# A change to a kernel

A Trainium2 kernel in raw Bass. Each change is traced through the code before it is run; then its result is given, and at the end why.

## The inputs

From the reference program:

~~~python
D_MODEL = 1024
BATCH = 1
SEQ = 256
DEPTH = 2
MEM_LEN = 256
RNN_WIDTH = D_MODEL
RNN_BLOCKS = 4
RNN_BLOCK = RNN_WIDTH // RNN_BLOCKS
CONV_WIDTH = 4
LRU_C = 8.0
HEAD_DIM = 64
N_Q_HEADS = D_MODEL // HEAD_DIM
N_KV_HEADS = 2
GROUP = N_Q_HEADS // N_KV_HEADS
ATTN_WIDTH = N_Q_HEADS * HEAD_DIM
KV_WIDTH = N_KV_HEADS * HEAD_DIM
WINDOW = 128
BLOCK = 128
ROPE_THETA = 500000.0
ROT_DIM = HEAD_DIM // 4
IN_COLS = 2 * RNN_WIDTH + ATTN_WIDTH + 2 * KV_WIDTH + 2 * D_MODEL
CROSS_HEADS = 4
CROSS_HEAD_DIM = D_MODEL // CROSS_HEADS
CROSS_WIDTH = CROSS_HEADS * CROSS_HEAD_DIM
D_FF = -(-8 * D_MODEL // (3 * 256)) * 256
LN_EPS = 1e-5
DEEPNORM_ALPHA = (2 * DEPTH) ** 0.25
DEEPNORM_BETA = (8 * DEPTH) ** -0.25
NEG_INF = -1e30
DEPTH_2 = 1
GRID_W = 64
CTX_LEN = 256
MIX_W = D_MODEL
NA_HEADS = 8
NA_HEAD_DIM = 64
NA_W = NA_HEADS * NA_HEAD_DIM
NA_KH = 8
NA_KW = 16
SGU_GROUPS = 8
SGU_W = MIX_W - NA_W
SGU_GROUP_DIM = SGU_W // SGU_GROUPS
SGU_CHUNK = 128
N_GROUPS = 4
def setup_inputs(seed=0):
    out = dict(first_inputs(seed))
    for name, value in second_inputs(seed + 1).items():
        if name != "x":
            out[name + "_2"] = value
    return out
def setup_inputs(seed=0):
    import zlib
    import numpy as np
    out = dict(_drawn_inputs(seed))
    spreads = {}
    factors = {'conv_b': 6.834,
     'b_rg': 42.13,
     'b_ig': 28.933,
     'sinks': 8.0,
     'q_gain_2': 8.0,
     'k_gain_2': 8.0,
     'rpb_2': 8.0,
     'sgu_ln_2': 200.0,
     'sgu_b_2': 200.0,
     'out_gain_2': 70.4,
     'rg_b_2': 200.0,
     're_b_2': 200.0,
     'rg_w_2': 5.676,
     're_w_2': 6.408,
     'w1_2': 4.788,
     'w3_2': 4.336,
     'w2_2': 4.396}
    for name, (base, spread) in spreads.items():
        noise = np.random.default_rng([zlib.crc32(name.encode()), seed]).standard_normal(out[name].shape)
        drawn = base * np.exp(spread * noise) if base else spread * noise
        out[name] = __import__('jax').numpy.asarray(drawn.astype(out[name].dtype))
    for name, factor in factors.items():
        out[name] = (out[name] * factor).astype(out[name].dtype)
    return out
~~~

## The kernel

This version passes the check below. Parts that the changes do not touch are left out, as marked.

~~~python
from contextlib import ExitStack
import numpy as np
import concourse.bass as bass
from concourse import mybir
F = mybir.dt.float32
R = mybir.dt.float32r
ALU = mybir.AluOpType
ACT = mybir.ActivationFunctionType
AX = mybir.AxisListType
S = 256
D = 1024
DEPTH = 2
# ... lines 13 to 23 left out
def stream_plan():
# ... lines 25 to 28 left out
    def mlp(a, a2, b, l, n, split):
# ... lines 30 to 33 left out
        def down(c):
            e, j = (l, c) if split is None else (c // split, c % split)
            plan.append((b, e, j * 256, 256, ((0, 1024),)))
# ... lines 37 to 48 left out
    for l in range(DEPTH):
        for c in range(6):
            wide("w_in", l, c * 512)
        plan.append(("w_in", l, 0, 1024, ((3072, 256),)))
        plan.append(("w_rg", l, 0, 1024, ((0, 256),)))
        plan.append(("w_ig", l, 0, 1024, ((0, 256),)))
# ... lines 55 to 76 left out
    for c in range(2):
        wide("w_out_2", 0, c * 512)
# ... lines 79 to 82 left out
class Queue:
    def __init__(self, sem):
        self.sem, self.n, self.items, self.seen = sem, 0, [], {}
    def wait(self, tokens):
        for t in tokens:
# ... lines 88 to 93 left out
            if self.seen.get(id(sem), 0) < value:
                self.seen[id(sem)] = value
                self.items.append(lambda e, sem=sem, value=value: e.wait_ge(sem, value))
    def put(self, fn, waits, inc=True):
        self.wait(waits)
        if inc:
            self.n += 1
            sem = self.sem
            self.items.append(lambda e: fn(e).then_inc(sem, 1))
            return (sem, self.n)
        self.items.append(fn)
# ... lines 105 to 107 left out
def build(nc, ins, outs):
    ctx = ExitStack()
    with ctx:
# ... lines 111 to 117 left out
        h = sb("h", [128, 2, D])
        P0 = [sb(f"P0{k}", [128, 8, S], R) for k in "hl"]
        P1 = [sb(f"P1{k}", [128, 8, S], R) for k in "hl"]
        memT = sb("memT", [128, 8, S])
        arena = sb("arena", [128, 6144])
        lnb = sb("lnb", [128, 2, D])
# ... lines 124 to 141 left out
        PE, AC, VE, GP = (Queue(sem(n)) for n in ("s_pe", "s_act", "s_dve", "s_pool"))
# ... lines 143 to 145 left out
        def arr(off, *shape):
            n = 1
            for x in shape:
                n *= x
            v = tail[:, off - 6144:off - 6144 + n] if off >= 6144 else arena[:, off:off + n]
            if len(shape) == 2:
                v = v.rearrange("p (a b) -> p a b", a=shape[0])
            if len(shape) == 3:
                v = v.rearrange("p (a b c) -> p a b c", a=shape[0], b=shape[1])
            return v
# ... lines 156 to 160 left out
        def act(out, in_, func, *w, bias=0.0, scale=1.0, acc=None):
            if acc is None:
                return AC.put(lambda e: e.activation(out, in_, func, bias=bias, scale=scale), w)
            return AC.put(lambda e: e.activation(out, in_, func, bias=bias, scale=scale, accum_out=acc), w)
# ... lines 165 to 185 left out
        def load(dst, src, *w, s=None):
            q = sem(s)
            SP.wait(w)
            SP.items.append(lambda e: e.dma_start(dst, src).then_inc(q, 16))
# ... lines 190 to 200 left out
        def split(pair, src, *w, free=None, mul=None):
            hi, lo = pair
            a = act(hi, src, ACT.Copy, list(w), free, scale=1.0 if mul is None else mul)
# ... lines 204 to 211 left out
        for n, u in enumerate(plan):
            if u[0] not in WHOLE:
                split_no[n] = len(order)
                order.append(n)
# ... lines 216 to 224 left out
        def emit_dma():
            while state["dma"] < NU:
# ... lines 227 to 231 left out
                SP.items.append(lambda e, n=n: e.dma_start(raw[:, n % RAW, :], ins["ws"][n])
                                .then_inc(s_raw[n % RAW], 16))
        def split_half():
# ... lines 235 to 238 left out
            if n not in slot_of:
                j = used.index(min(used, key=lambda x: -1 if x is None else x))
                free = state["start"] if used[j] is None else spl_free[used[j]]
                if used[j] is not None and free is None:
                    return False
                used[j] = i
                slot_of[n] = (j, free)
            j, free = slot_of[n]
            f = state["half"]
            c = slice(f * 1024, (f + 1) * 1024)
            tok = split([x[:, c] for x in slots[j]], raw[:, n % RAW, c], here(n), free=free)
# ... lines 250 to 261 left out
        def feed(k):
            for _ in range(k):
                split_half()
# ... lines 265 to 281 left out
        side = []
        def tick():
            state["n"] += 1
            if state["n"] % state["pace"] == 0 and side and next(side[0], "end") == "end":
                side.pop(0)
            if state["slow"]:
                feed(1)
        def finish_side():
            while side:
                if next(side[0], "end") == "end":
                    side.pop(0)
# ... lines 293 to 297 left out
        SP.items.append(lambda e: e.dma_start(raw[:, 0, :], ins["ws"][0]).then_inc(s_raw[0], 16))
# ... lines 299 to 313 left out
        def to_fm(src, t, ks, dst, *w, free=None, scale=None, shift=None, mul=None, tb=(7, 6), tmp=None):
            tok = []
            for g in range(0, len(ks), 4):
                i = (g // 4) % 2
                b = tb[(g // 4) % len(tb)]
                bank = banks[b]
                for j in range(4):
                    k = ks[g + j]
                    p = tr(bank[:, j * 128:(j + 1) * 128], src[:, k * 128:(k + 1) * 128],
                           c_ident, list(w), bankfree[b], inc=(j == 3))
                ps = bank[:, :].rearrange("p (a b) -> p a b", a=4)
                k = ks[g]
                ix = (slice(None), slice(k, k + 4), slice(t * 128, (t + 1) * 128))
                if not isinstance(dst, list):
                    v = copy_by(g // 4, dst[ix], ps, p, free)
                    bankfree[b] = [v]
                elif scale is None:
                    v = split(part(dst, *ix), ps, p, free=free, mul=mul)
                    bankfree[b] = [v]
                else:
                    q = tmp[:, i * 512:(i + 1) * 512].rearrange("p (a b) -> p a b", a=4)
                    for j in range(4):
                        s_, b_ = scale[:, k + j:k + j + 1], (0.0 if shift is None else shift[:, k + j:k + j + 1])
                        if g:
                            m = ts(q[:, j, :], ps[:, j, :], s_, b_, ALU.mult, ALU.add, p, free, fm_tmp[i])
                        else:
                            m = act(q[:, j, :], ps[:, j, :], ACT.Identity, p, free, fm_tmp[i], scale=s_, bias=b_)
                    bankfree[b] = [m]
                    v = split(part(dst, *ix), q, m, free=free)
                    fm_tmp[i] = v
                tok.append([v])
            return tok, p
        def gemm_tm(name, srcs, bank_of, evac, cols=512, by_src=False):
            per = 2048 // cols
            units = [take(name, per) for _ in range(8 // per)]
            last = len(units) - 1
            for ui, i in ([(u, i) for i in range(len(srcs)) for u in range(last + 1)] if by_src else
                          [(u, i) for u in range(last + 1) for i in range(len(srcs))]):
                n, w, tok = units[ui]
                x, t, ready = srcs[i]
                b = bank_of(i)
                for kk in range(per):
                    k = ui * per + kk
                    m = mm3(banks[b][:, 0:cols], part(x, slice(None), k, slice(t * 128, (t + 1) * 128)),
                            part(w, slice(None), kk), k == 0, k == 7, tok,
                            ready[0] if k < 4 and len(ready) == 2 else ready,
                            bankfree[b] if k == 0 else None, inc=(kk == per - 1))
                if ui == last:
                    bankfree[b] = evac(i, banks[b], m)
                if i == len(srcs) - 1:
                    release(n, m)
                tick()
# ... lines 366 to 385 left out
        L = {"lnb": None, "P1": None, "h": [[c_h[0]], [c_h[1]]]}
        def load_ln(l, which):
            return [load(lnb[:, i, :], rows_of(ins[f"ln{which}_{k}"], D, l * D), L["lnb"], s=f"d_{k}{l}{which}")
                    for i, k in enumerate("gb")]
        def ln_half(rs, t, n, bank, m):
            x = h[:, t, n * 512:(n + 1) * 512]
            r = stt(x, x, ALPHA, bank[:, :], ALU.mult, ALU.add, m, L["h"][t])
# ... lines 393 to 404 left out
        def normalise(l, which, rs, gb, out, free, fm=True):
# ... lines 406 to 408 left out
            for t in range(2 if fm else 0):
                tok, turned[t] = to_fm(h[:, t, :], t, range(8), P0, rs[t], free=free, scale=vec[:, vo:vo + 8],
                                       shift=vec[:, vo + 8:vo + 16], tmp=arr(A_Q, 1024))
                out["t"].append(tok)
                yield
            for t in range(2):
# ... lines 415 to 417 left out
                L["h"][t] = [v]
                L["lnb"] = v
                yield
        cs = smv(640, 16)
        c_cs = act(cs, cs, ACT.Silu, c_cond)
        cols = smv(560, 64)
        A = {"row": None, "turn": []}
# ... lines 425 to 427 left out
        def turn_row():
            while A["turn"]:
                A["turn"].pop()()
# ... lines 431 to 443 left out
        def ada_cols(c, b=4, b2=5):
            a = ada_row(b)
            pump()
            def turn():
                for j in range(4):
                    m = tr(banks[b2][:, 2 * j:2 * j + 2], row[:, j * 128:(j + 1) * 128], a, c_ident, bankfree[b2],
                           inc=(j == 3))
                A["row"] = m
                ps = banks[b2][:, 0:8].rearrange("p (a b) -> p a b", a=4)
                o = 4 * c if c < 4 else 32 + 4 * (c - 6)
                bb = b_ada[:, 4 * c:4 * c + 4]
                v = tt(cols[:, o:o + 4], ps[:, :, 0], bb, ALU.add, m, c_vec)
                if c < 4:
                    v = tt(cols[:, 16 + o:20 + o], ps[:, :, 1], bb, ALU.add, m)
                bankfree[b2] = [v]
                A[c] = v
            A["turn"].append(turn)
        A_XC, A_RA, A_I, A_T, A_G = 0, 2048, 4096, 6144, 8192
        A_GATE = 10240
        A_Q = 14336
        V_CW, V_CB, V_RG, V_IG, V_LAM = 0, 32, 40, 48, 56
        def softplus_setup():
# ... lines 466 to 471 left out
            a = act(y, y, ACT.Exp, a, scale=-1.0)
# ... lines 473 to 485 left out
        def mem_setup():
            M = {}
            toks = []
            for t in range(2):
                tok, p = to_fm(ctm[:, t, :], t, range(8), memT, c_mem, tb=(5, 4))
                toks.append(tok)
                yield
            L["memT"], L["lnb"] = toks, p
        def mixer(l, ready, phase):
            vo = l * NVEC
            xc, ra, gi, tn, gg = (arr(o, 8, 256) for o in (A_XC, A_RA, A_I, A_T, A_G))
            sg = arr(A_GATE, 2, 2, D)
            qkv = arr(A_Q, 2, 1280)
            C = {}
            conv = [None] * 8
            def xr_evac(c):
                def evac(j, ps, m):
# ... lines 503 to 506 left out
                    for f in (f0, f0 + 1):
                        a = act(xc[:, f, :], ps[:, f - f0, :], ACT.Identity, m, phase, c_vec, scale=w(3, f),
                                bias=vec[:, vo + V_CB + f:vo + V_CB + f + 1])
                    for f in (f0, f0 + 1):
# ... lines 511 to 515 left out
                        out.append(v)
# ... lines 517 to 524 left out
            for c in range(2):
                gemm_fm("w_in", P0, ready, (2 * c, 2 * c + 1), xr_evac(c))
            for c in range(2):
                gemm_fm("w_in", P0, ready, (2 * c, 2 * c + 1), gr_evac(c))
# ... lines 529 to 533 left out
            src = [(P0, t, ready) for t in range(2)]
            for c in range(2):
                gemm_tm("w_in", src, lambda i, c=c: 2 * c + i, qkv_evac(c * 512, 512))
            if l == 0:
                side.append(mem_setup())
            gemm_tm("w_in", src, lambda i: i, qkv_evac(1024, 256), cols=256)
            finish_side()
            def rotate():
                k3 = qkv[:, :, 0:1152].rearrange("p t (n d) -> p t n d", d=64)
                for t in range(2):
                    x1, x2 = k3[:, t, :, 0:8], k3[:, t, :, 8:16]
                    c, s_ = (bcast_mid(rope[:, t, i, :], 18) for i in range(2))
                    tmp = [arr(A_GATE + 3072 + 144 * i, 18, 8) for i in range(4)]
                    a = tt(tmp[0], x1, c, ALU.mult, C["q"], c_rope, phase, C.get("rot"))
                    b = tt(tmp[1], x2, s_, ALU.mult, C.get("rot"))
                    a2 = tt(tmp[2], x2, c, ALU.mult, C.get("rot"))
                    b2 = tt(tmp[3], x1, s_, ALU.mult, C.get("rot"))
                    a = tt(x1, tmp[0], tmp[1], ALU.subtract, a, b, b2)
                    C["rot"] = tt(x2, tmp[2], tmp[3], ALU.add, a2, b2)
# ... lines 553 to 571 left out
            def recurrence():
                for f in range(8):
                    a1 = act(tn[:, f, :], ra[:, f, :], ACT.Tanh, C["r"], phase, c_sp,
                             scale=sp8[:, 0, 8 * l + f:8 * l + f + 1])
                    a2 = act(ra[:, f, :], ra[:, f, :], ACT.Exp, a1, scale=sp8[:, 1, 8 * l + f:8 * l + f + 1])
                    if f % 2:
# ... lines 578 to 581 left out
                        yield
                for f in range(0, 8, 4):
                    s_ = slice(f, f + 4)
                    a = act(tn[:, s_, :], tn[:, s_, :], ACT.Sqrt, v)
                    v2 = tt(gi[:, s_, :], gi[:, s_, :], tn[:, s_, :], ALU.mult, a, g1)
                    yield
                    for k in range(f, f + 4):
                        v3 = VE.put(lambda e, k=k: e.tensor_tensor_scan(xc[:, k, :], ra[:, k, :], gi[:, k, :], 0.0,
                                                                        ALU.mult, ALU.add), [v2])
                        if k % 2:
                            yield
                    v = tt(xc[:, s_, :], xc[:, s_, :], gg[:, s_, :], ALU.mult, v3, C["gg"])
                    C["yT"] = split(part(P1, slice(None), s_), xc[:, s_, :], v, free=L["P1"])
                    yield
            side.append(recurrence())
            def gate_evac(which, c):
                def evac(t, bank, m):
                    C["sg"] = act(sg[:, which, t, c * 512:(c + 1) * 512], bank[:, :], ACT.Tanh, m, phase, C["rot"],
                                  scale=0.5)
                    return [C["sg"]]
                return evac
            for c in range(4):
                gemm_tm("w_in", src, lambda i, c=c: 2 * (c % 2) + i, gate_evac(c // 2, c % 2))
# ... lines 605 to 607 left out
            qT, kT = arr(0, 8, 256), arr(2048, 2, 256)
            Sb = [arr(2560 + 512 * i, 512) for i in range(3)]
            PTb = [arr(4096 + 512 * i, 4, 128) for i in range(2)]
            kd = arr(5120, 2, 256)
            mx, nm, den, rd = (smv(256 + 32 * i, 32) for i in range(4))
            es = smv(384, 32)
            def attention():
# ... lines 615 to 620 left out
                for t in range(2):
                    for g in range(2):
# ... lines 623 to 629 left out
                        tok.append(a)
# ... lines 631 to 636 left out
                    tok.append(a)
                    yield
# ... lines 639 to 665 left out
                def turn(i):
                    s_ = Sb[i % 3]
                    for j in range(4):
                        m = tr(banks[7][:, j * 128:(j + 1) * 128], s_[:, j * 128:(j + 1) * 128], exp_tok[i],
                               bankfree[7], inc=(j == 3))
                    sfree[i % 3] = m
                    a = copy_by(i, PTb[i % 2], banks[7][:, :].rearrange("p (a b) -> p a b", a=4), m,
                                ptfree[i % 2], e0)
                    bankfree[7] = [a]
                    pt_tok[i] = a
                def weigh(i):
                    t, h0, nh = groups[i]
                    J = t + 1
                    for j in range(nh):
                        hd = h0 + 2 * j
                        for jt in range(J):
                            m = mm(banks[6][:, (hd % 8) * 64:(hd % 8 + 1) * 64], PTb[i % 2][:, j * J + jt, :],
                                   qkv[:, jt, 1152 + 64 * (hd // 8):1216 + 64 * (hd // 8)], jt == 0, jt == J - 1,
                                   pt_tok[i], bankfree[6], inc=(j == nh - 1 and jt == J - 1))
                    ptfree[i % 2] = m
                    if h0 % 8 == (1, 5)[t]:
                        g = h0 // 8
                        o = 16 * t + 8 * g
                        v = tt(es[:, o:o + 8], sink[:, l, 8 * g:8 * g + 8], mx[:, o:o + 8], ALU.subtract)
                        a = act(es[:, o:o + 8], es[:, o:o + 8], ACT.Exp, v)
                        v = tt(rd[:, o:o + 8], den[:, o:o + 8], es[:, o:o + 8], ALU.add, a)
                        v = recip(rd[:, o:o + 8], rd[:, o:o + 8], v)
                        v = tt(qkv[:, t, 512 * g:512 * g + 512].rearrange("p (a b) -> p a b", a=8),
                               banks[6][:, :].rearrange("p (a b) -> p a b", a=8), bcast(rd[:, o:o + 8], 64),
                               ALU.mult, v, m)
# ... lines 696 to 706 stand in the diff
                C["yfm"] = [to_fm(qkv[:, t, 0:1024], t, range(8), P1, C[("y", t, 0)], C[("y", t, 1)], free=L["P1"])[0]
                            for t in range(2)]
            side.append(attention())
            mg = sg[:, 0, :, :]
            mfm = [[], []]
            def br_evac(which, c):
                def evac(t, bank, m):
# ... lines 714 to 721 left out
            src = [(P1, t, [C["yT"]]) for t in range(2)]
            mem = []
            for c in range(2):
                gemm_tm("w_br_rnn", src, lambda i, c=c: 2 * c + i, br_evac(0, c))
                if c == 0:
                    mem = [split(part(P0, slice(None), slice(4 * i, 4 * i + 4)), memT[:, 4 * i:4 * i + 4, :],
                                 L["memT"], free=hfree) for i in range(2)]
            L["P1"] = PE.last()
            ckT, v_tm = arr(6144, 8, 256), arr(8192, 2, D)
# ... lines 731 to 741 left out
            for c in range(2):
                gemm_fm("ckv_w", P0, mem, (2 * c, 2 * c + 1), k_evac(c))
            src = [(P0, t, [[m] for m in mem]) for t in range(2)]
            for c in range(2):
                gemm_tm("ckv_w", src, lambda i, c=c: 2 * c + i, v_evac(c))
# ... lines 747 to 749 left out
            src = [(P1, t, C["yfm"][t]) for t in range(2)]
            gemm_tm("w_br_attn", src, lambda i: i, br_evac(1, 0))
            def turn_merged(c):
                for t in range(2):
                    mfm[t] += to_fm(mg[:, t, :], t, range(4 * c, 4 * c + 4), P0, C[("mg", t, c)], free=mfree, mul=0.5,
                                    tb=(7 - t,))[0]
                    yield
            side.append(turn_merged(0))
            gemm_tm("w_br_attn", src, lambda i: 2 + i, br_evac(1, 1))
# ... lines 759 to 761 left out
            side.append(turn_merged(1))
            L["P1"] = PE.last()
            src = [(P0, t, mfm[t]) for t in range(2)]
            gemm_tm("w_out", src, lambda i: i, res_evac(rs, 0))
            gemm_tm("w_out", src, lambda i: 2 + i, res_evac(rs, 1), by_src=True)
            return C, gb, rs
        def cross(l, C, gb, rs):
            kT, v_tm = arr(6144, 8, 256), arr(8192, 2, D)
            qT, Pb = arr(0, 8, 256), arr(2048, 8, 256)
            PTb = [arr(4096 + 512 * i, 4, 128) for i in range(2)]
            X, N = {}, {}
            mend = C["attn_end"]
            side.append(normalise(l, 1, rs, gb, N, PE.last()))
# ... lines 775 to 783 left out
            for c in range(2):
                gemm_fm("cq_w", P0, N["t"], (2 * c, 2 * c + 1), q_evac(c))
            den, mx, nm = smv(256, 8), smv(264, 8), smv(272, 8)
            def attend():
                pt = {}
                ptfree = [None, None]
                def scores(t, hp):
# ... lines 791 to 801 left out
                    for j in range(2):
                        a = act(Pb[:, o + j, :], ps[:, j, :], ACT.Exp, v, mend, scale=0.0625,
# ... lines 804 to 808 left out
                def turn(hd):
                    b = 4 + hd % 2
                    for t in range(2):
                        for k in range(2):
                            m = tr(banks[b][:, (2 * k + t) * 128:(2 * k + t + 1) * 128],
                                   Pb[:, 4 * t + hd, k * 128:(k + 1) * 128], X[(t, hd // 2)], bankfree[b],
                                   inc=(t == 1 and k == 1))
                    a = copy_by(hd, PTb[hd % 2], banks[b][:, :].rearrange("p (a b) -> p a b", a=4), m,
                                ptfree[hd % 2], mend)
                    bankfree[b] = [a]
                    pt[hd] = a
                def weigh(hd):
                    b = 2 + hd % 2
                    for dt in range(2):
                        for k in range(2):
                            m = mm(banks[b][:, dt * 256:(dt + 1) * 256],
                                   v_tm[:, k, hd * 256 + dt * 128:hd * 256 + (dt + 1) * 128],
                                   PTb[hd % 2][:, 2 * k:2 * k + 2, :].rearrange("p a b -> p (a b)"), k == 0, k == 1,
                                   pt[hd], C["v"], bankfree[b], inc=(dt == 1 and k == 1))
                    ptfree[hd % 2] = m
                    ps = banks[b][:, :].rearrange("p (a b) -> p a b", a=2)
                    a = split(part(P1, slice(None), slice(2 * hd, 2 * hd + 2)), ps, m, free=L["P1"])
                    bankfree[b] = [a]
                    X[("o", hd)] = a
                for hp in range(2):
                    for t in range(2):
                        scores(t, hp)
                        if t:
                            yield
                turn(0)
                turn(1)
                yield
                for hd in range(2, 6):
                    weigh(hd - 2)
                    if hd < 4:
                        turn(hd)
                    if hd % 2:
                        yield
            at = attend()
            next(at)
            side.append(at)
# ... lines 850 to 854 left out
            src = [(P1, t, oT) for t in range(2)]
            gemm_tm("co_w", src, lambda i: i, res_evac(rs, 0))
            gemm_tm("co_w", src, lambda i: 2 + i, res_evac(rs, 1), by_src=True)
            L["P1"] = PE.last()
            side.append(normalise(l, 2, rs, gb, N, PE.last()))
# ... lines 860 to 863 left out
        def mlp(nch, up, down, ready, gate, paired=False):
            hb = arr(0, 4, 256)
            sb_ = arr(1024, 4, 256)
            start = now()
            done = {}
            def turn_hidden(c):
                p = c % 2
                for t in range(2):
                    for k in range(2):
                        m = tr(banks[7][:, (2 * k + t) * 128:(2 * k + t + 1) * 128],
                               hb[:, (2 * c + t) % 4, k * 128:(k + 1) * 128], done[("hid", c, t)], bankfree[7],
                               inc=(t == 1 and k == 1))
                done[("tr", c)] = m
                a = split(part(P1, slice(None), slice(2 * p, 2 * p + 2)),
                          banks[7][:, :].rearrange("p (a b) -> p a b", a=2), m, free=[start, done.get(("B", c - 2))])
                bankfree[7] = [a]
                done[("hT", c)] = a
            def up_chunk(c):
                units = [take(up, 4) for _ in range(2)]
                for ui, t in ((0, 0), (0, 1), (1, 0), (1, 1)):
                    b = 4 + (2 * c + t) % 3
                    n, w, tok = units[ui]
                    for kk in range(4):
                        k = ui * 4 + kk
                        m = mm3(banks[b][:, :], part(P0, slice(None), k, slice(t * 128, (t + 1) * 128)),
                                part(w, slice(None), kk), k == 0, k == 7, tok,
                                ready[t][0] if k < 4 else ready[t], bankfree[b] if k == 0 else None, inc=(kk == 3))
                    if ui == 0:
                        if t == 1 and c and ("tr", c - 1) not in done:
                            turn_hidden(c - 1)
# ... lines 894 to 909 left out
            def down_chunk(c):
                if ("tr", c - 1) not in done:
                    turn_hidden(c - 1)
                p = (c - 1) % 2
                n, w, tok = take(down, 2)
                for t in range(2):
                    for hf in range(2):
                        b = 2 * hf + t
                        for k in range(2):
                            m = mm3(banks[b][:, :], part(P1, slice(None), 2 * p + k, slice(t * 128, (t + 1) * 128)),
# ... lines 920 to 935 left out
            L["P1"] = PE.last()
            return done
        sq = arr(4096, D)
        ctxr = memT[:, :, :].rearrange("p a b -> p (a b)").rearrange("p (t d) -> p t d", t=2)
        cn = []
        ss, rs_ = smv(200, 8), smv(208, 8)
        Q = {"sq": None}
        def rms_rows(i, src, n, dst, *w):
            a = act(sq[:, 0:n], src, ACT.Square, list(w), Q["ph"], Q["sq"], acc=ss[:, i:i + 1])
            Q["sq"] = a
            v = ts(ss[:, i:i + 1], ss[:, i:i + 1], 1.0 / n, EPS, ALU.mult, ALU.add, a)
            g = gtt(rs_[:, i:i + 1], ss[:, i:i + 1], mhalf[:, 0:1], ALU.pow, v)
            return ts(dst, src, rs_[:, i:i + 1], None, ALU.mult, None, g, list(w), Q["ph"])
        hT = [to_fm(h[:, t, :], t, range(8), P0, c_h[t])[0] for t in range(2)]
# ... lines 950 to 952 left out
        for l in range(DEPTH):
            C, gb, rs = mixer(l, hT, now())
            if l == DEPTH - 1:
                c_ctx = load(ctxr, ins["ctx"].rearrange("a (t p) d -> p (a t) d", p=128), C["attn_end"], s="d_ctx")
            tok = cross(l, C, gb, rs)
            if l == DEPTH - 1:
                Q["ph"] = now()
                def ctx_rows():
                    for t in range(2):
                        cn.append(rms_rows(2 + t, ctxr[:, t, :], D, ctxr[:, t, :], c_ctx))
                        yield
                side.append(ctx_rows())
# ... lines 965 to 971 left out
            side.append(normalise(l, 3, rs, gb, N, PE.last(), fm=l < DEPTH - 1))
# ... lines 973 to 978 left out
        ph = now()
        bias = arr(A_GATE, 2, 8, 256)
        c_bias = load(bias, ins["bias"], ph, s="d_bias")
        gab = lnb
        c_gab = [load(gab[:, i, :], rows_of(ins["b_ada"], D, o), L["lnb"], s=f"d_gab{i}")
                 for i, o in enumerate((2048, 5120))]
        rb = smv(400, 20)
        c_rb = [load(smv(400, 4), rows_of(ins["rg_b"], 4), ph, s="d_rb0"),
                load(smv(404, 16), rows_of(ins["re_b"], 16), ph, s="d_rb1")]
        xs = arr(2048, 2, D)
        Q["ph"] = ph
        v1 = ts(cols[:, 8:16], cols[:, 8:16], 1.0, None, ALU.add, None, [A[c] for c in range(4)])
# ... lines 991 to 998 stand in the diff
        ona = memT[:, 0:4, :].rearrange("p a b -> p (a b)").rearrange("p (t d) -> p t d", t=2)
        ub, vb = arr(A_Q, 2, 512), arr(A_Q + 1024, 2, 512)
        Z = {}
        def rms_heads(i, bank, m, dst, gain, kcol):
            ps = bank[:, :].rearrange("p (a b) -> p a b", a=8)
            a = act(sqb, bank[:, :], ACT.Square, m, ph, Z.get("sq"))
            s8, r8 = smv(216 + 8 * (i % 2), 8), smv(232 + 8 * (i % 2), 8)
            v = red(s8, sqb.rearrange("p (a b) -> p a b", a=8), ALU.add, a)
            Z["sq"] = v
# ... lines 1008 to 1010 left out
            v = tt(nb.rearrange("p (a b) -> p a b", a=8), ps, bcast(r8, 64), ALU.mult, g, Z.get(("n", i)), ph)
            def turn():
                yield
                b = 6 + i % 2
                for j in range(4):
                    t_ = tr(banks[b][:, j * 128:(j + 1) * 128], nb[:, j * 128:(j + 1) * 128], v, bankfree[b], inc=(j == 3))
                Z[("n", i)] = t_
                e_ = ts(dst[:, :, kcol:kcol + 128], banks[b][:, :].rearrange("p (a b) -> p a b", a=4), gain, None,
                        ALU.mult, None, t_, ph)
                bankfree[b] = [e_]
                Z["qk"] = e_
                yield
            side.append(turn())
            return [v]
        def ada_wide(i, o):
            a = ada_row(0)
            m = mm(banks[1][:, :], sel[:, :], row[:, :], True, True, a, c_sel, bankfree[1], inc=True)
            A["row"] = m
            g_ = gab[:, i, o * 512:(o + 1) * 512]
            v = tt(g_, g_, banks[1][:, :], ALU.add, m, c_gab)
# ... lines 1031 to 1040 stand in the diff
        def v2_evac(i, bank, m):
            Z["v"] = copy_by(i, vt[:, (i + 2) % 4, :], bank[:, :], m, ph, Z.get("v"))
            return [Z["v"]]
        gemm_tm("w_in_2", both, lambda i: i, lambda i, bank, m: rms_heads(i, bank, m, kT, kg, kcol[i]))
        gemm_tm("w_in_2", both, lambda i: (4, 5, 0, 1)[i], v2_evac)
        gemm_tm("w_in_2", xsrc, lambda i: 2 + i, lambda i, bank, m: rms_heads(i, bank, m, qT, qg, i * 128))
        def gelu_evac(dst, key):
            def evac(i, bank, m):
                Z[key if key == "u" else (key, i)] = act(dst[:, i, :], bank[:, :], ACT.Gelu_apprx_tanh, m, ph)
                return [AC.last()]
            return evac
        gemm_tm("w_in_2", xsrc, lambda i: i, gelu_evac(ub, "u"))
        finish_side()
        ph2 = now()
        Sb = [arr(512 * i, 512) for i in range(3)]
        PTb = [arr(1536 + 512 * i, 4, 128) for i in range(2)]
        mx2, nm2, dn2 = smv(256, 16), smv(272, 16), smv(288, 16)
        y2 = arr(2560, 2, D)
        sq = arr(A_Q + 2048, 512)
        ws = memT[:, 4:8, :].rearrange("p a b -> p (a b)").rearrange("p (a b) -> p a b", a=8)
        c_ws = load(ws, ins["sgu_w"], ph2, s="d_ws")
        lnw = arr(4608, 512)
        c_lnw = load(lnw, rows_of(ins["sgu_ln"], 512), ph2, s="d_lnw")
        Q["ph"] = ph2
        def attention2():
# ... lines 1066 to 1068 left out
            def scores(i):
# ... lines 1070 to 1072 left out
                m = mm(banks[b][:, :], qT[p:p + 64, hd // 2, t * 128:(t + 1) * 128], kT[p:p + 64, hd // 2, :], True, True,
                       Z["qk"], bankfree[b], inc=True)
# ... lines 1075 to 1082 left out
            def turn(i):
                for j in range(4):
                    m = tr(banks[7][:, j * 128:(j + 1) * 128], Sb[i % 3][:, j * 128:(j + 1) * 128], ex[i], bankfree[7],
                           inc=(j == 3))
                sfree[i % 3] = m
                a = act(PTb[i % 2], banks[7][:, :].rearrange("p (a b) -> p a b", a=4), ACT.Copy, m, ptfree[i % 2], ph2)
                bankfree[7] = [a]
                pt[i] = a
            def weigh(i):
                t, hd = items[i]
                for j in range(4):
                    m = mm(banks[6][:, hd * 64:(hd + 1) * 64], PTb[i % 2][:, j, :], vt[:, j, hd * 64:(hd + 1) * 64],
                           j == 0, j == 3, pt[i], Z["v"], bankfree[6], inc=(j == 3))
                ptfree[i % 2] = m
                if hd == 7:
                    v = recip(dn2[:, 8 * t:8 * t + 8], dn2[:, 8 * t:8 * t + 8], ex[i])
                    v = tt(ona[:, t, :].rearrange("p (a b) -> p a b", a=8), banks[6][:, :].rearrange("p (a b) -> p a b", a=8),
                           bcast(dn2[:, 8 * t:8 * t + 8], 64), ALU.mult, v, m, ph2)
# ... lines 1101 to 1111 stand in the diff
        def gating(t):
            o = 304 + 16 * t
            a = VE.put(lambda e: e.bn_stats(smv(o, 6), vb[:, t, :]), [Z[("vs", t)]])
            a = VE.put(lambda e: e.bn_aggr(smv(o + 6, 2), smv(o, 6)), [a])
            b_ = ts(smv(o + 8, 1), smv(o + 7, 1), EPS, None, ALU.add, None, a)
            g = gtt(smv(o + 9, 1), smv(o + 8, 1), mhalf[:, 0:1], ALU.pow, b_)
            v = ts(vb[:, t, :], vb[:, t, :], smv(o + 6, 1), smv(o + 9, 1), ALU.subtract, ALU.mult, g)
            v = tt(vb[:, t, :], vb[:, t, :], lnw, ALU.mult, v, c_lnw)
            yield
# ... lines 1121 to 1128 left out
            v = tt(x, x, ub[:, t, :], ALU.mult, v, Z["u"])
            yield
            Z[("sg", t)] = rms_rows(5 + 2 * t, x, 512, y2[:, t, 512:1024], v)
        side.append(attention2())
        gemm_tm("w_in_2", xsrc, lambda i: 2 + i, gelu_evac(vb, "vs"))
        xfree = PE.last()
        for t in range(2):
            g_ = gating(t)
            next(g_)
            side.append(g_)
        finish_side()
        yt = [to_fm(y2[:, t, :], t, range(8), P0, Z[("na", 0)], Z[("na", 1)], Z[("sg", t)], scale=ogain, free=xfree,
# ... lines 1141 to 1146 stand in the diff
                s_ = slice(c * 512, (c + 1) * 512)
# ... lines 1148 to 1167 stand in the diff
                m = mm3(banks[4][:, 20 * t:20 * t + 20], part(P0, slice(None), k, slice(t * 128, (t + 1) * 128)),
                        [rwh[:, k, :], rwl[:, k, :]], k == 0, k == 7, fT[t], c_rws, bankfree[4], inc=(k == 7))
        rows = [p[:, :, :].rearrange("p a b -> p (a b)").rearrange("p (t d) -> p t d", t=2) for p in P1]
        rfree = now()
        for i in range(8):
            p, t, g = i // 4, (i // 2) % 2, i % 2
            b = (6, 7, 5)[i % 3]
            for j in range(4):
                k = 4 * g + j
                m_ = tr(banks[b][:, j * 128:(j + 1) * 128], f32(P0[p][:, k, t * 128:(t + 1) * 128]), fT[t], bankfree[b],
# ... lines 1178 to 1186 left out
        v = tt(lg, banks[4][:, 0:40].rearrange("p (a b) -> p a b", a=2), bcast_mid(rb, 2), ALU.add, m, c_rb, Q["ph"])
# ... lines 1188 to 1237 left out
        def finish(done):
            fo = [arr(4096 + 512 * i, 512) for i in range(4)]
            for t in range(2):
                for n in range(2):
                    s_ = slice(n * 512, (n + 1) * 512)
                    o = fo[2 * n + t]
                    v = tt(o, banks[2 * n + t][:, :], gab[:, 1, s_], ALU.mult, done[("acc", t, n)], Z[("g", 1)])
                    v = tt(h[:, t, s_], h[:, t, s_], o, ALU.add, v)
                SP.wait([v])
                SP.items.append(lambda e, t=t: e.dma_start(outs[0][0, t * 128:(t + 1) * 128, :], h[:, t, :])
                                .then_inc(s_out, 16))
            SP.items.append(lambda e: e.wait_ge(s_out, 32))
# ... lines 1250 to 1257 left out
        def sparse():
            hb, sb_ = arr(0, 2, 256), arr(1024, 2, 256)
# ... lines 1260 to 1266 left out
            def gather(e):
                for g in range(2):
# ... lines 1269 to 1276 left out
                    T["x", e, g] = split(part(P0, slice(None), slice(4 * g, 4 * g + 4), slice(0, 128)), ps, m,
                                         free=[p0_free, g_("up", e - 1)])
                    bankfree[b] = [T["x", e, g]]
            def back(b):
                return P0[0][:, 4 + 2 * b:6 + 2 * b, 128:256]
# ... lines 1282 to 1294 left out
            def up(e, c):
                b = 4 + c
                for ui, (n, w, tok) in enumerate([take("w1_2", 4) for _ in range(2)]):
                    for kk in range(4):
                        k = 4 * ui + kk
                        m = mm3(banks[b][:, :], part(P0, slice(None), k, slice(0, 128)), part(w, slice(None), kk),
                                k == 0, k == 7, tok, T["x", e, ui], bankfree[b] if k == 0 else None, inc=(kk == 3))
                    if ui == 0:
                        release(n, m)
                        feed(1)
                        if c:
                            turn_hidden(e, 0)
                        feed(1)
# ... lines 1308 to 1314 left out
                feed(1)
            def turn_hidden(e, c):
                for k in range(2):
                    m = tr(banks[7][:, k * 128:(k + 1) * 128], hb[:, c, k * 128:(k + 1) * 128], T["hid", e, c],
                           bankfree[7], inc=(k == 1))
                T["tr", e, c] = m
                v = split(part(P0, slice(None), slice(2 * c, 2 * c + 2), slice(128, 256)),
                          banks[7][:, 0:256].rearrange("p (a b) -> p a b", a=2), m, free=[p0_free, g_("dn", e - 1, c)])
                bankfree[7] = [v]
                T["hT", e, c] = v
            def down(e, c):
                n, w, tok = take("w2_2", 2)
                for hf in range(2):
                    b = 4 + hf
                    cols_ = slice(hf * 512, (hf + 1) * 512)
                    for k in range(2):
                        m = mm3(banks[b][:, :], part(P0, slice(None), 2 * c + k, slice(128, 256)),
                                part(w, slice(None), k, cols_), c == 0 and k == 0, c == 1 and k == 1, tok,
                                T["hT", e, c], bankfree[b] if c == 0 and k == 0 else None, inc=(k == 1))
                    if c:
                        v = split(part(Y, slice(None), cols_), banks[b][:, :], m, free=[start, g_("sc", e - 1)])
                        bankfree[b] = [v]
                        T["y", e, hf] = v
                T["dn", e, c] = m
                release(n, m)
# ... lines 1340 to 1347 left out
                        done[("acc", t, hf)] = m
                T["sc", e] = m
            onehot(0)
            gather(0)
            turn_onehot(0)
            onehot(1)
            state["slow"] = True
            feed(2)
# ... lines 1356 to 1366 stand in the diff
                if e + 1 < NEXP:
# ... lines 1368 to 1376 stand in the diff
            mlp_ready = fT
            finish(mlp(2 * NEXP, "w1_2", "w2_2", mlp_ready, lambda c, t: gate[:, 16 * t + c // 2:16 * t + c // 2 + 1],
                       paired=True))
        engines = (SP, AC, VE, PE)
        for q in engines:
            q.wait([v_flag])
        saved = [(q.n, dict(q.seen), q.items) for q in engines]
# ... lines 1384 to 1386 left out
        for way in (sparse, dense):
# ... lines 1388 to 1399 left out
            ways.append([q.items for q in engines])
# ... lines 1401 to 1427 left out
def _layout(x):
# ... lines 1429 to 1435 left out
    for i, (name, l, r, rows, runs) in enumerate(plan):
        a = one[name](l) if name in one else w[name][l]
        parts = []
        for run in runs:
            src, (c, n) = (a, run) if len(run) == 2 else (two[run[0]](l), run[1:])
            parts.append(src[r:r + rows, c:c + n].reshape(rows // 128, 128, n).transpose(1, 0, 2))
        ws[i] = np.concatenate(parts, axis=2).reshape(128, 2048)
    cols = []
    def col(a):
        a = a.reshape(-1, 128)
        cols.extend(a)
# ... lines 1447 to 1469 left out
    rw = np.concatenate([w["rg_w_2"][0], w["re_w_2"][0].transpose(1, 0, 2).reshape(D, 16)], axis=1)
    return {
        "ws": ws, "vecs": np.stack(cols, axis=1), "ident": np.eye(128, dtype=f32), "pos": np.tile(np.array([4, 3, 2, 1], f32), (128, 2)),
# ... lines 1473 to 1481 left out
def kernel(**inputs):
# ... lines 1483 to 1491 left out
    out = nc.dram_tensor("out_0_dram", (1, S, D), _mybir.dt.float32, kind="ExternalOutput").ap()
# ... lines 1493 to 1495 left out
~~~

## The check

Each version is built for the chip and then run in the instruction-level simulator with its race detector on. The run must end, and the outputs must be finite and agree with the reference within bounds. A version can fail by a data race, a semaphore race, a deadlock, NaN or inf, wrong values, a read of memory that it has not written, or a refusal by the build. The simulator fills memory that was never written with NaN and refuses most reads of bytes that still belong to an earlier tile.

## Change 1, to the kernel above

~~~diff
--- before.py
+++ after.py
@@ -696,11 +696,11 @@
                         bankfree[6] = [v]
                         C[("y", t, g)] = v
                 n = len(groups)
-                for i in range(n + 3):
-                    if i >= 3:
-                        weigh(i - 3)
-                    if 2 <= i < n + 2:
-                        turn(i - 2)
+                for i in range(n + 5):
+                    if i >= 5:
+                        weigh(i - 5)
+                    if 3 <= i < n + 3:
+                        turn(i - 3)
                     if i < n:
                         scores(i)
                     yield
@@ -991,8 +991,9 @@
         v2 = ts(cols[:, 24:32], cols[:, 24:32], 1.0, None, ALU.add, None, v1)
         v3 = ts(cols[:, 40:48], cols[:, 40:48], 1.0, None, ALU.add, None, [A[c] for c in range(6, 10)])
         xn = [rms_rows(t, h[:, t, :], D, xs[:, t, :], L["h"][t]) for t in range(2)]
-        cT = [to_fm(ctxr[:, t, :], t, range(8), P1, cn[t], scale=cols[:, 24:32], shift=cols[:, 16:24],
-                    free=[L["P1"], v2, v1], tb=(7, 6), tmp=arr(A_Q, 1024))[0] for t in range(2)]
+        def ctx_fm(t):
+            return to_fm(ctxr[:, t, :], t, range(8), P1, cn[t], scale=cols[:, 24:32], shift=cols[:, 16:24],
+                    free=[L["P1"], v2, v1], tb=(7, 6), tmp=arr(A_Q, 1024))[0]
         kT, vt, qT = arr(6144, 4, 512), arr(8192, 4, 512), arr(5120, 4, 256)
         sqb = arr(4096, 512)
         nrm = [arr(512 * i, 512) for i in range(4)]
@@ -1031,10 +1032,16 @@
             bankfree[1] = [v]
             Z[("g", i)] = v
             pump()
+        cT, xT = [], [[], []]
         for o in range(2):
+            cT.append(ctx_fm(o))
             ada_wide(0, o)
-        xT = [to_fm(xs[:, t, :], t, range(8), P0, xn[t], scale=cols[:, 8:16], shift=cols[:, 0:8], free=[v1] + ph,
-                    tb=(5, 4), tmp=arr(A_Q, 1024))[0] for t in range(2)]
+        def x_fm():
+            for t in range(2):
+                xT[t] += to_fm(xs[:, t, :], t, range(8), P0, xn[t], scale=cols[:, 8:16], shift=cols[:, 0:8],
+                               free=[v1] + ph, tb=(5, 4), tmp=arr(A_Q, 1024))[0]
+                yield
+        side.append(x_fm())
         xsrc = [(P0, t, xT[t]) for t in range(2)]
         both = [(P1, t, cT[t]) for t in range(2)] + xsrc
         kcol = (256, 384, 0, 128)
@@ -1101,11 +1108,11 @@
                     bankfree[6] = [v]
                     Z[("na", t)] = rms_rows(4 + 2 * t, ona[:, t, :], 512, y2[:, t, 0:512], v)
             n = len(items)
-            for i in range(n + 3):
-                if i >= 3:
-                    weigh(i - 3)
-                if 2 <= i < n + 2:
-                    turn(i - 2)
+            for i in range(n + 5):
+                if i >= 5:
+                    weigh(i - 5)
+                if 3 <= i < n + 3:
+                    turn(i - 3)
                 if i < n:
                     scores(i)
                 yield
@@ -1141,6 +1148,9 @@
                     tmp=arr(A_GATE, 1024))[0] for t in range(2)]
         ysrc = [(P0, t, yt[t]) for t in range(2)]
         Q["ph"] = now()
+        xs = arr(2560, 2, D)
+        sq = arr(5120, D)
+        xn_ = {}
         mo = [arr(512 * i, 512) for i in range(4)]
         def merge_evac(c):
             def evac(t, bank, m):
@@ -1148,20 +1158,19 @@
                 o = mo[2 * c + t]
                 v = tt(o, bank[:, :], gab[:, 0, s_], ALU.mult, m, Z[("g", 0)], Q["ph"])
                 Z[("x", t, c)] = tt(h[:, t, s_], h[:, t, s_], o, ALU.add, v)
+                if c:
+                    xn_[t] = rms_rows(t, h[:, t, :], D, xs[:, t, :], Z[("x", t, 0)], Z[("x", t, 1)])
                 return [v]
             return evac
         for c in range(2):
             if c == 0:
                 cst = arr(2048, 384)
                 c_cst = load(cst, ins["cst"], Q["ph"], s="d_cst")
-            gemm_tm("w_out_2", ysrc, lambda i, c=c: 2 * c + i, merge_evac(c))
+            gemm_tm("w_out_2", ysrc, lambda i, c=c: 2 * c + i, merge_evac(c), by_src=c == 1)
         yfree = PE.last()
         fT = []
-        xs = arr(2560, 2, D)
-        sq = arr(5120, D)
         for t in range(2):
-            xn_ = rms_rows(t, h[:, t, :], D, xs[:, t, :], Z[("x", t, 0)], Z[("x", t, 1)])
-            fT.append(to_fm(xs[:, t, :], t, range(8), P0, xn_, scale=cols[:, 40:48], shift=cols[:, 32:40],
+            fT.append(to_fm(xs[:, t, :], t, range(8), P0, xn_[t], scale=cols[:, 40:48], shift=cols[:, 32:40],
                             free=[yfree, v3], tmp=arr(A_GATE, 1024))[0])
         for t in range(2):
             for k in range(8):
@@ -1356,11 +1365,14 @@
             for e in range(NEXP):
                 up(e, 0)
                 up(e, 1)
+                feed(1)
+                down(e, 0)
+                turn_hidden(e, 1)
+                feed(1)
                 if e + 1 < NEXP:
                     gather(e + 1)
                 feed(1)
-                down(e, 0)
-                turn_hidden(e, 1)
+                down(e, 1)
                 feed(1)
                 if e:
                     scatter(e - 1)
@@ -1368,9 +1380,7 @@
                     turn_onehot(e + 1)
                     if e + 2 < NEXP:
                         onehot(e + 2)
-                feed(1)
-                down(e, 1)
-                feed(3)
+                feed(2)
             scatter(NEXP - 1)
             finish(done)
         def dense():
~~~

### Trace

1. The diff, hunk by hunk.
 - Hunk 1: in `attention`, `turn` lags `scores` by 3 instead of 2 and `weigh` by 5 instead of 3. It touches `Sb` (3 slots), `PTb` (2 slots), and banks 6 and 7.
 - Hunk 2: the `cT` build becomes `ctx_fm(t)`: P1, `arr(A_Q,1024)`, banks 7 and 6.
 - Hunk 3: `ctx_fm(o)` is interleaved with `ada_wide(0, o)`. `xT` becomes two lists filled by a side generator `x_fm`: P0, banks 5 and 4.
 - Hunk 4: the same lag change in `attention2`.
 - Hunk 5: `xs`, `sq` and `xn_` are named before the merge, and `rms_rows` moves into `merge_evac`.
 - Hunk 6: the second `w_out_2` gemm goes `by_src`, and the loop uses `xn_[t]`.
 - Hunks 7 and 8: in `sparse`, `down(e, 0)` precedes `gather(e + 1)`, `down(e, 1)` precedes `scatter(e - 1)`, and the feeds are regrouped.

2. Hunk 1, slots. Does a third pending score tile overrun `Sb`? At i=3 the body runs `turn(0)` and then `scores(3)`. `turn(0)` sets `sfree[0]`, and slot 3%3=0 is the one reused, so the token exists beforehand. For `PTb`, at i=5 `weigh(0)` sets `ptfree[0]`, then `turn(2)` writes slot 0 and passes `ptfree[i % 2]` as a wait. At the last trip, i=n+4, `weigh(n-1)` runs; `turn(n-1)` ran at i=n+2. Every group gets one of each. The `h0 % 8` tail in `weigh` reads `den` after waiting on an Exp placed behind all earlier ACT work; the Trainium skill (PSUM page) calls the ScalarE queue strict FIFO. The counts are sound.

3. Hunk 4 has the same arithmetic with `Sb[i % 3]` and `PTb[i % 2]`. `turn(i)` waits `ptfree[i % 2]` and `weigh` waits `pt[i]`. At hd==7, `recip` waits `ex[i]`. This closes the same way.

4. Hunks 2 and 3, `ctx_fm`. Its waits are `[L["P1"], v2, v1]` and `cn[t]`, all set before the loop. `tmp` is guarded by `fm_tmp[i]`. Banks 7 and 6 differ from bank 1, which `ada_wide` writes, and `ada_row(0)` is given bank 0. Neither `ctx_fm` nor `x_fm` calls `take`, so the weight order stands.

5. Hunk 3, `x_fm`. Can a matmul on P0 be emitted while `xT[t]` is still empty? `xT[t] += ...` mutates the list that `xsrc` holds, so the object is right. In `gemm_tm`, `both` gives order (u0,i0), (u0,i1), (u0,i2), (u0,i3), with a `tick()` after each. With one generator step per tick and `x_fm` at the head of `side`, t=0 is filled after i0 and t=1 after i1, and i2 is the first P0 user. The value of `state["pace"]` and whether `side` is empty here stand in left-out lines. The printed lines show no fault, only that the fit is exact.

6. `x_fm` memory. `xs` is words 2048–4095, `nrm` 0–2047, `sqb` 4096–4607, `qT` 5120–6143, and `tmp` 14336–15359. `ub` shares `tmp`, but its Gelu waits for a matmul that itself waits on the `xT` splits. No overlap is open.

7. Hunks 5 and 6. `xs` at 2560–4607 and `sq` at 5120–6143 are now live during the merge. `mo` is 0–2047 and `cst` 2048–2431, so they are disjoint. With `Q["ph"] = now()` preceding, `rms_rows` waits for older users. `Z[("x", t, 0)]` is set in the c=0 gemm, before c=1 reads it. With `by_src`, each `evac` still fires at `ui == last`, and `release` fires at i==1, the last reader of each unit. `xn_[0]` and `xn_[1]` are both set before the `fT` loop.

8. Hunks 7 and 8, weight order and feeds. The `take` sequence per expert stays w1 ×4, `down(e,0)`, `down(e,1)`. Feeds before `down(e,0)` are 1, between the two downs 2, and after the second 3, as before. Slot recycling therefore sees the same relative sequence.

9. `gather(e+1)` between the two downs. `down` leaves partial sums in banks 4 and 5 from c=0 to c=1. The gather's bank choice is in left-out lines, so nothing is concluded there. Its P0 write waits `g_("up", e - 1)`, which is `up(e)` for `gather(e+1)`, already emitted.

10. `down(e,1)` against `scatter(e-1)`. Who protects `Y`? `down` writes it with `v = split(part(Y, slice(None), cols_), banks[b][:, :], m, free=[start, g_("sc", e - 1)])`. The index carries no e, so expert e overwrites expert e-1's rows in the same bytes. The protection is the token `T["sc", e - 1]`, which `scatter` stores with `T["sc", e] = m`.
 - Trip e=0: `down(0,1)` writes Y(0); no scatter follows. `g_("sc", -1)` is empty, and `g_` must tolerate that in passing code.
 - Trip e=1, old order: `scatter(0)` reads Y(0), sets `T["sc",0]`, then `down(1,1)` waits for it.
 - Trip e=1, new order: `down(1,1)` is emitted first, when `T["sc",0]` does not exist, so its `free` gives no scatter wait. Only then is `scatter(0)` emitted.
 - Middle trip e=7: `down(7,1)` looks up `("sc",6)`, which is set only later in the same trip. Each trip from 1 to the last repeats this.

11. Does another edge order the pair? The `split` writing Y(1) waits on the PE token m from `down(1,1)`, which precedes `scatter(0)` on PE; it does not wait for `scatter(0)`'s matmuls. The body of `scatter` is partly left out, but the tokens Y(1) produces, `T["y", 1, hf]`, belong to expert 1; `scatter(0)` concerns expert 0. The `feed(1)` between them puts split work on other queues and no PE wait in any printed line. Thus the PE read of Y by `scatter(0)` and the split write of Y(1) run on different engines without an edge. The Trainium skill (architecture page) says engines are parallel and that unsynchronised access to the same memory is a hazard. Were an edge to put that write before the read, `scatter(0)` would read expert 1's rows with expert 0's selection, which gives wrong sums.

12. Weighing. `Y` is reused before its reader is emitted, on every trip after the first of `sparse`. The conditional choice between `sparse` and `dense` depends on a flag in left-out lines, but the sparse path is the tuned one. The race detector should meet the unordered read and write of `Y` before any output comparison; wrong values would be the second symptom. The `x_fm` pacing is a lesser, unproven risk. The forecast is a data race on `Y`.

Verdict before the run: it fails with a data race (chance of passing: 5 in 100).

### Result

The version failed with a data race.

~~~text
RaceCondition: Single-core race (core 0)
WRITE(Yh) without proper synchronization with prior op READ(Yh) which is PE instruction #6628, but this WRITE is only synchronized with PE instructions through #6619.
Prior Instruction I-14918 :  PE Matmult out=[dt.float32@bank1_set:[[512, 128], [1, 512]]] in=[dt.float32r@Yh_set:[[1024, 128], [1, 512]], dt.float32r@P0h_set+1408:[[2048, 128], [1, 128]]] start_tensor_calc=True stop_tensor_calc=False tile_size=(128, 128) tile_position=(0, 0) 
Current Instruction I-2639 : ACT Activation wait:S[s_pe]>=762 out=[dt.float32r@Yh_set:[[1024, 128], [1, 512]]] in=[dt.float32@bank4_set:[[512, 128], [1, 512]], 0, 1, 0] func=ActivationFunctionType.Copy  update:S[s_act]++1
~~~

## Trying a fix

Step 10 found it: I-2639 is the split of bank 4 into Yh, synchronized with PE only through #6619; the unfinished reader is I-14918, PE #6628, a scatter matmul. `T["sc", e - 1]` must exist before `down(e, 1)` looks it up, so only `scatter(e - 1)` moves.

~~~diff
--- before.py
+++ after.py
@@ -1373,8 +1373,8 @@
                     gather(e + 1)
                 feed(1)
+                if e:
+                    scatter(e - 1)
                 down(e, 1)
                 feed(1)
-                if e:
-                    scatter(e - 1)
                 if e + 1 < NEXP:
                     turn_onehot(e + 1)
~~~

With `scatter(e - 1)` emitted first, `g_("sc", e - 1)` returns its last PE token, and the split into `Y` waits for every earlier scatter matmul. The order of `take` and `feed` is unchanged. `gather(e + 1)` still sits inside the open sums of banks 4 and 5, and its bank is not printed; use of either could give wrong sums. That and a hidden fault in the later tail are the remaining risks. Chance of passing: 87 in 100.

The patched version passed the check.

The run confirms that emitting `scatter(e - 1)` before `down(e, 1)` cures the race, in the simulator (the patched version was not run on a chip). It gives up the second down's place ahead of the scatter; the gather still sits between the downs. No run tested any hunk alone. Indexing `Y` by expert parity, with the wait moved to `("sc", e - 2)`, would be another mend if there is room for a second `Y`; it was not run. "a scatter matmul" and "returns its last PE token" rest on left-out lines.

## Why change 1 failed

The rule is in the code: a token must be stored before the overwriting call looks it up, unless another edge orders the overwrite after the read. Before the change, each trip after the first emitted the scatter first, so the lookup for `Y` found it. A chip could go wrong too, because the skill's architecture page calls unsynchronised concurrent access to the same memory a real hazard, and the scatter could sum another expert's rows.

The trace in hindsight. The forecast before the first run was right. Step 10 decided it, and step 11 found no other edge.

Step 1 is false where it gives hunk 5 "`rms_rows` moves into `merge_evac`": hunk 5 only names `xs`, `sq` and `xn_`; the call is added in hunk 6.

Step 5 is false in "the fit is exact". At one step per tick, t=0 is filled after i0 and used at i2, and t=1 after i1 and used at i3: one tick to spare each.

Step 12's "the sparse path is the tuned one" was a guess, and what step 10 says of `g_` rested on left-out lines. The patched version keeps `x_fm` and the gather between the downs, so the pacing doubt of step 5 and the bank doubt of step 9 are settled for the simulator.

To carry over. When a change reorders emitted calls that share a buffer, check that each guard token looked up by the overwriting call is already stored by the reader's call at that point in the emission order, or that another edge orders the overwrite after the read.
